# A change to a kernel

A Trainium2 kernel in raw Bass. Each change is traced through the code before it is run; then its result is given, and at the end why.

## The inputs

From the reference program:

~~~python
D_MODEL = 1024
BATCH = 1
SEQ = 512
DEPTH = 2
MIX_WIDTH = D_MODEL
MLA_WIDTH = D_MODEL // 2
SGU_WIDTH = D_MODEL // 4
POOL_WIDTH = D_MODEL // 4
MLA_HEADS = 4
V_HEAD = MLA_WIDTH // MLA_HEADS
QK_NOPE = 64
QK_ROPE = 32
QK_HEAD = QK_NOPE + QK_ROPE
Q_LORA = D_MODEL // 4
KV_LORA = D_MODEL // 8
ROPE_THETA = 10000.0
Q_BLOCK = 128
SGU_HEADS = 4
SGU_HEAD_DIM = SGU_WIDTH // SGU_HEADS
CHUNK = 128
POOL_WINDOWS = (2, 4, 8, 16)
POOL_GROUPS = len(POOL_WINDOWS)
POOL_GROUP_DIM = POOL_WIDTH // POOL_GROUPS
IN_WIDTH = Q_LORA + KV_LORA + QK_ROPE + 2 * SGU_WIDTH + POOL_WIDTH
FFN_HIDDEN = -(-8 * D_MODEL // (3 * 256)) * 256
EPS = 1e-6
N_MIXERS = 3
PLE_DIM = 256
D_FF = 4 * D_MODEL
RMS_EPS = 1e-6
SC_WIDTH = 3
ATTN_HEAD_DIM = 128
ATTN_HEADS_PER_GROUP = D_MODEL // ATTN_HEAD_DIM
DILATED_PATTERNS = ((128, 1), (512, 4), (2048, 16))
N_ATTN_GROUPS = len(DILATED_PATTERNS)
ROPE_THETA_2 = 500000.0
ROPE_DIM = ATTN_HEAD_DIM // 4
D_RNN = 1280
N_LRU_BLOCKS = 10
def setup_inputs(seed=0):
    out = dict(first_inputs(seed))
    for name, value in second_inputs(seed + 1).items():
        if name != "x":
            out[name + "_2"] = value
    return out
def setup_inputs(seed=0):
    import zlib
    import numpy as np
    out = dict(_drawn_inputs(seed))
    spreads = {}
    factors = {'g_mix_norm': 3.517,
     'g_q_lat': 8.0,
     'g_kv_lat': 4.245,
     'g_q_head': 7.304,
     'g_k_head': 7.752,
     'g_sgu_v': 46.781,
     'b_spatial': 34.461,
     'g_out_mla': 19.668,
     'g_out_sgu': 25.855,
     'g_out_pool': 30.512,
     'g_ffn_norm': 6.238,
     'norm_ple_2': 64.0,
     'norm_mix_2': 8.0,
     'norm_mlp_2': 8.0,
     'attn_w_qkv_2': 8.0,
     'attn_w_o_2': 8.0,
     'ple_w_gate_2': 3.58}
    for name, (base, spread) in spreads.items():
        noise = np.random.default_rng([zlib.crc32(name.encode()), seed]).standard_normal(out[name].shape)
        drawn = base * np.exp(spread * noise) if base else spread * noise
        out[name] = __import__('jax').numpy.asarray(drawn.astype(out[name].dtype))
    for name, factor in factors.items():
        out[name] = (out[name] * factor).astype(out[name].dtype)
    return out
~~~

## The kernel

This version passes the check below. Parts that the changes do not touch are left out, as marked.

~~~python
import math
from contextlib import ExitStack, contextmanager
import numpy as np
import concourse.bass as bass
from concourse import mybir
F32 = mybir.dt.float32
F32R = mybir.dt.float32r
BF16 = mybir.dt.bfloat16
I32 = mybir.dt.int32
ACT = mybir.ActivationFunctionType
ALU = mybir.AluOpType
P = 128
# ... lines 13 to 15 left out
Q_LORA, KV_LORA, ROPE = 256, 128, 32
NOPE, QK_HEAD, V_HEAD, HEADS = 64, 96, 128, 4
# ... lines 18 to 27 left out
TOK = T // P
LOW_PIECES = 4
HALF = T // 2
LAST_TILES = [(m, slice(0, T), m) for m in range(6)] + \
    [(m, slice(h * HALF, (h + 1) * HALF), (6 if h == 0 else 0) + m - 6) for h in range(2) for m in (6, 7)]
# ... lines 33 to 37 left out
COLUMN_AT = {name: sum(n for _, n in COLUMNS[:i]) for i, (name, _) in enumerate(COLUMNS)}
N_COLUMNS = sum(n for _, n in COLUMNS)
# ... lines 40 to 90 left out
def two_pi_parts():
    parts, rest = [], 2 * math.pi
    for _ in range(3):
# ... lines 94 to 114 left out
def build(nc, a):
    ctx = ExitStack()
    with ctx:
# ... lines 118 to 134 left out
        ones = sb("ones", [P, P])
# ... lines 136 to 209 left out
        ps = ctx.enter_context(nc.psum_tensor("psum", [P, 8, T], F32))
# ... lines 211 to 219 left out
        piece_landed = [[sem(f"piece_landed{n}_{q}") for q in range(LOW_PIECES)] for n in range(PIECED)]
# ... lines 221 to 223 left out
        x_gained = sem("x_gained")
        ones_set = sem("ones_set")
# ... lines 226 to 299 left out
        def gcol(c, rows=P):
            return cols[0:rows, c:c + 1]
# ... lines 302 to 340 left out
        def _(sp):
            def piece(n, q):
                part = slice(q * SLAB // LOW_PIECES, (q + 1) * SLAB // LOW_PIECES)
# ... lines 344 to 368 left out
            for h in range(2):
                part = slice(h * HALF, (h + 1) * HALF)
# ... lines 371 to 375 left out
        def _(pool):
            pool.memset(ones[:], 1.0).then_inc(ones_set, 1)
# ... lines 378 to 385 left out
            def split_pieces(n):
                s = n % 2
                for q in range(LOW_PIECES):
                    part = slice(q * SLAB // LOW_PIECES, (q + 1) * SLAB // LOW_PIECES)
# ... lines 390 to 397 left out
            def split(s, landed, n):
                pool.wait_ge(stage_landed[s], landed)
                pool.nop(nofuse=True)
                for q in range(LOW_PIECES):
                    part = slice(q * SLAB // LOW_PIECES, (q + 1) * SLAB // LOW_PIECES)
# ... lines 403 to 405 left out
                for q in range(LOW_PIECES):
                    part = slice(q * SLAB // LOW_PIECES, (q + 1) * SLAB // LOW_PIECES)
# ... lines 408 to 443 left out
            def pieces(n, highs, lows):
                s = n % 2
                for q in highs:
                    part = slice(q * SLAB // LOW_PIECES, (q + 1) * SLAB // LOW_PIECES)
# ... lines 448 to 454 left out
                for q in lows:
                    part = slice(q * SLAB // LOW_PIECES, (q + 1) * SLAB // LOW_PIECES)
# ... lines 457 to 500 left out
        def _(pe):
# ... lines 502 to 512 left out
            def take(p, b):
                at_least(pe, drained[b], p.drain[b] + used[b])
                used[b] += 1
# ... lines 516 to 518 left out
            def rms_sum(p):
                take(p, 7)
# ... lines 521 to 523 left out
                pe.matmul(ps[:, 7, :], ones[:], W[:, ACC, :], start=True, stop=True).then_inc(summed, 1)
            def token_sum(p, b, tiles):
                take(p, b)
# ... lines 527 to 529 left out
                for c in range(TOK):
                    last = pe.matmul(ps[:, b, c:c + 1], W[:, ACC, c * P:(c + 1) * P], ones[:, 0:1], start=True, stop=True)
                last.then_inc(summed, 1)
            def spread_norm(p, b):
                take(p, b)
# ... lines 535 to 545 left out
            def first_slab(p, banks):
# ... lines 547 to 549 left out
                for m in range(2):
                    take(p, banks[m])
# ... lines 552 to 561 left out
            def second_slab(p, banks):
                for b in banks:
                    take(p, b)
# ... lines 565 to 573 left out
            def plain_slab(p, j, banks, rh=x_high, rl=x_low_part):
                pe.wait_ge(slab_split, p.slab + j + 1)
                slab_two_tiles((p.slab + j) % 2, banks, lambda b: take(p, b), rh, rl)
            def down(p, j0, slabs, hh, hl, hid0):
                def body(slot, split_at, hid_at, at, first, last):
                    pe.wait_ge(slab_split, split_at)
                    pe.wait_ge(hidden_low, hid_at)
                    for m in range(8):
                        if first:
                            take(p, m)
# ... lines 584 to 617 left out
            def out_projection(p, rh, rl, part_ready):
                j0 = KINDS[p.kind]["slabs"] - 4
                pe.wait_ge(slab_split, p.slab + j0 + 1)
                for ks in (range(0, 6), range(6, 8)):
                    for m in range(2):
                        if ks[0] == 0:
                            take(p, m)
# ... lines 625 to 639 left out
            def conv(p):
# ... lines 641 to 645 left out
                for j in range(6):
                    s = s0 + j
                    pe.wait_ge(slab_split, s + 1)
                    slab_two_tiles(s % 2, (2 * (j % 3), 2 * (j % 3) + 1), lambda b: take(p, b), x_high, x_low_part)
                out_projection(p, tiles(hh2), tiles(hl2), lambda k: pe.wait_ge(hidden_low, p.hidden + k + 1))
            def half_sum(h, squares):
                pe.wait_ge(squares_added, sums[0] + squares)
                for c in range(2):
                    at = h * HALF + c * P
                    last = pe.matmul(ps[:, 2 + h, c:c + 1], W[:, ACC, at:at + P], ones[:, 0:1], start=True, stop=True)
# ... lines 656 to 661 left out
            def last_gates(p):
                s = (p.slab + 4) % 2
                for n, (m, part, b) in enumerate(LAST_TILES[6:]):
                    take(p, b)
                    for k in range(8):
                        if (n, k) == (3, 5):
                            take(p, 2)
                            half_sum(0, 8)
                        last = triple(ps[:, b, part], *blk(s, 2 * k + m - 6), xh[:, k, part], xl[:, k, part], k == 0, k == 7)
                    last.then_inc(last_tile_done, 1)
                half_turn(0)
            def ple(p):
                pe.wait_ge(slab_split, p.slab + 1)
                pe.wait_ge(split_low, split_base_ple(p) + 2)
                s = p.slab % 2
                for m in range(8):
                    take(p, m)
                    for kk in range(2):
                        last = triple(ps[:, m, :], *blk(s, 8 * kk + m), ph[:, kk, :], pl[:, kk, :], kk == 0, kk == 1)
                    last.then_inc(tile_done if m < 7 else slab_done, 1)
                for j in range(4):
                    pe.wait_ge(slab_split, p.slab + 2 + j)
                    if j == 0:
                        take(p, 0)
                        take(p, 1)
                        for k in range(8):
                            pe.wait_ge(x_low, 8 * p.norm + k + 1)
                            for m in range(2):
                                last = triple(ps[:, m, :], *blk((p.slab + 1) % 2, 2 * k + m), xh[:, k, :], xl[:, k, :],
                                              k == 0, k == 7)
                                if k == 7:
                                    last.then_inc(tile_done if m == 0 else slab_done, 1)
                        rms_sum(p)
                        continue
                    if j == 3 and p.layer == 1:
                        last_gates(p)
                        continue
                    for m in range(2):
                        take(p, 2 * j + m)
                        for k in range(8):
                            last = triple(ps[:, 2 * j + m, :], *blk((p.slab + 1 + j) % 2, 2 * k + m), xh[:, k, :], xl[:, k, :],
                                          k == 0, k == 7)
                        last.then_inc(tile_done if m == 0 else slab_done, 1)
            def turn_rstd(p, b):
                take(p, b)
                pe.wait_ge(rstd_ready, p.sums + 1)
                for c in range(TOK):
                    last = pe.transpose(ps[:, b, c * P:(c + 1) * P], rstd[:, c * P:(c + 1) * P], ident[:])
                last.then_inc(rstd_turned, 1)
            narrow = [0]
            def turn_rstd_twice(p, b):
                take(p, b)
                pe.wait_ge(rstd_ready, p.sums + 1)
                for n in range(2 * TOK):
                    src = by_class(rstd[0:64, :])[:, n] if n < TOK else rstd[0:64, (n - TOK) * P:(n - TOK + 1) * P]
                    last = pe.transpose(ps[:, b, n * 64:(n + 1) * 64], src, ident[0:64, 0:64])
                last.then_inc(rstd_turned, 1)
            def narrow_sum(rows, at):
                n = narrow[0]
                pe.wait_ge(narrow_squares, n + 1)
                for c in range(TOK):
                    last = pe.matmul(ps[:, 6, at + c:at + c + 1], W[rows, n % 2, c * P:(c + 1) * P], ones[rows, 0:1],
                                     start=True, stop=True)
                last.then_inc(narrow_summed, 1)
                narrow[0] += 1
            def paired_sum(j):
                n = narrow[0]
                pe.wait_ge(narrow_squares, n + 1)
                sums_of = ps[:, 6, 16 + 2 * TOK * j:16 + 2 * TOK * (j + 1)].rearrange("p (e c) -> p c e", c=TOK)
                for c in range(TOK):
                    last = pe.matmul(sums_of[:, c], W[:, n % 2, c * P:(c + 1) * P], halves[:, 0:2], start=True, stop=True)
                last.then_inc(narrow_summed, 1)
                narrow[0] += 1
            def mix(p):
                L = p.layer
                s0 = p.slab
                first_slab(p, (0, 1))
                if L:
                    plain_slab(p, 1, (2, 3))
                else:
                    second_slab(p, (2, 3))
                    pe.wait_ge(ident_landed, 16)
                turn_rstd(p, 6)
                s = (s0 + 2) % 2
                pe.wait_ge(slab_split, s0 + 3)
                for c in range(TOK):
                    if c % 2 == 0:
# ... lines 749 to 762 stand in the diff
                for h in range(HEADS):
                    take(p, h % 2)
                    for kk in range(2):
                        last = triple(ps[:, h % 2, :], *blk(s, 2 * h + kk), lath[:, kk, :], latl[:, kk, :], kk == 0, kk == 1)
                    last.then_inc(tile_done, 1)
                    if h == 1:
                        take(p, 6)
                    if h >= 1:
                        narrow_sum(slice(0, QK_HEAD), TOK * (h - 1))
                for j in range(HEADS // 2):
                    take(p, 2 + j)
                    triple(ps[:, 2 + j, :], *blk(s, 8 + j), lath[:, 2, :], latl[:, 2, :], True, True).then_inc(tile_done, 1)
                    if j == 0:
                        narrow_sum(slice(0, QK_HEAD), TOK * 3)
                for c in range(TOK):
                    take(p, 4 + c % 2)
                    triple(ps[:, 4 + c % 2, :], lath[:, 2, c * P:(c + 1) * P], latl[:, 2, c * P:(c + 1) * P],
                           wh[:, s, 12 * P:16 * P], wl[:, s, 12 * P:16 * P], True, True) \
                        .then_inc(tile_done if c < 3 else slab_done, 1)
                    if c in (0, 2):
                        paired_sum(c // 2)
                def input_steps(j, steps):
                    slab = s0 + 4 if j >= 2 else s0 + 5
                    for k in steps:
                        if k == 0:
                            if j % 2 == 0:
                                pe.wait_ge(slab_split, slab + 1)
                            take(p, j)
                        last = triple(ps[:, j, :], *blk(slab % 2, 2 * k + j % 2), xh[:, k, :], xl[:, k, :], k == 0, k == 7)
                        if k == 7:
                            last.then_inc(tile_done if j % 2 == 0 else slab_done, 1)
                def spread(h):
                    b = 7 - h % 2
                    pe.wait_ge(factors_ready, L * HEADS + h + 1)
                    take(p, b)
                    for c in range(TOK):
                        last = pe.matmul(ps[0:QK_HEAD, b, c * P:(c + 1) * P], pt1[:, h, c * QK_HEAD:(c + 1) * QK_HEAD], ident[:],
                                         start=True, stop=True)
                    last.then_inc(factors_spread, 1)
                input_steps(2, range(8))
                input_steps(3, range(8))
                for h in range(HEADS):
                    spread(h)
                def gate_products():
                    pe.wait_ge(sgu_norm, L + 1)
                    for f in range(2):
                        take(p, 2 + f)
                        for c in range(TOK):
                            for e in range(2):
                                last = pe.matmul(ps[64 * e:64 * e + 64, 2 + f, c * P:(c + 1) * P],
                                                 vs[:, c, (2 * f + e) * 64:(2 * f + e) * 64 + 64], spat[:, 2 * f + e, :],
                                                 start=True, stop=True)
                        last.then_inc(z_done, 1)
                def pool_products():
                    for f in range(2):
                        take(p, 2 + f)
                        pe.wait_ge(pool_ready, 2 * L + f + 1)
                        for e in range(2):
                            last = pe.matmul(ps[64 * e:64 * e + 64, 2 + f, :], wpool[64 * e:64 * e + 64, f, :],
                                             pin[64 * e:64 * e + 64, f, 16:], start=True, stop=True)
                        last.then_inc(z_done, 1)
                between = {5: pool_products, 7: gate_products, 11: lambda: token_sum(p, 2, 2), 13: lambda: spread_norm(p, 2),
                           14: lambda: token_sum(p, 3, 2)}
                u_pairs = {0: (0, 0), 1: (0, 2), 2: (0, 4), 3: (0, 6), 4: (1, 0), 5: (1, 2), 6: (1, 4), 8: (1, 6)}
                def values(h):
                    r = TOK * h + TOK - 1
                    pe.wait_ge(drained[6 + r % 2], turned_count(p, r))
                    take(p, h % 2)
                    for kb in range(TOK):
                        last = pe.matmul(ps[:, h % 2, kb * P:], vt1[:, kb, h * V_HEAD:(h + 1) * V_HEAD],
                                         pt1[:, kb, kb * P:], start=kb == 0, stop=kb == TOK - 1)
                    last.then_inc(values_done, 1)
                steps = HEADS * TOK
                for t in range(steps + 2):
                    if t < steps:
                        h, i = divmod(t, TOK)
                        b = 4 + t % 2
                        if i == 0:
                            pe.wait_ge(head_ready, L * HEADS + h + 1)
                            fed = 7 - h % 2
                            pe.wait_ge(drained[fed], p.drain[fed] + (2 if fed == 7 else 4) + h // 2)
                        take(p, b)
# ... lines 845 to 853 left out
                    if t >= 2:
# ... lines 855 to 858 left out
                        take(p, b)
# ... lines 860 to 862 left out
                def out_part(m, parts):
                    if parts[0] == 6:
                        if m % 2 == 0:
                            pe.wait_ge(slab_split, s0 + 7 + m // 2)
                        take(p, m)
# ... lines 868 to 948 left out
            def attn(p):
# ... lines 950 to 971 left out
                for batch in range(2):
# ... lines 973 to 988 left out
                    for g in range(GROUPS):
                        for half in range(2):
# ... lines 991 to 998 left out
                            for c in range(TOK):
                                if (g, half, c) == (2, 1, 3):
                                    scores(H0 + 1, 0)
                                    exchange(H0)
                                if half == 0:
                                    take(p, 4 + c)
                                    if batch and g == 0:
                                        if c < 2:
                                            pe.wait_ge(pair_copied[c + 2], H0)
                                        else:
                                            pe.wait_ge(o_copied, H0 - 3 + c)
                                for k in range(4):
                                    kk = 4 * half + k
                                    if g == 0:
                                        la, lb = ah[:, kk, c * P:(c + 1) * P], al[:, kk, c * P:(c + 1) * P]
                                    else:
                                        la, lb = by_class(ah[:, kk, :])[:, c], by_class(al[:, kk, :])[:, c]
                                    last = triple(ps[:, 4 + c, :], la, lb, wh[:, s % 2, k * 512:(k + 1) * 512],
                                                  wl[:, s % 2, k * 512:(k + 1) * 512], kk == 0, kk == 7)
                                if half == 1 and c < 3:
                                    last.then_inc(tile_done, 1)
                            last.then_inc(slab_done, 1)
                    for j in range(BATCH_HEADS):
                        H = H0 + j
                        if j < BATCH_HEADS - 1:
                            if j:
                                scores(H + 1, 0)
                                exchange(H)
                            scores(H + 1, 1)
                            if j:
                                values_pair(H - 1, 2)
                                values_pair(H - 1, 3)
                            scores(H + 1, 2)
                            if j == 0:
                                for b in (4, 5):
                                    pe.wait_ge(drained[b], p.drain[b] + used[b])
                            turn_pair(H, 0)
                            scores(H + 1, 3)
                            turn_pair(H, 1)
                            if j == 0:
                                for b in (6, 7):
                                    pe.wait_ge(drained[b], p.drain[b] + used[b])
                            values_pair(H, 0)
                            turn_pair(H, 2)
                            values_pair(H, 1)
                            turn_pair(H, 3)
                        else:
                            values_pair(H - 1, 2)
                            values_pair(H - 1, 3)
                            exchange(H)
                    H = H0 + BATCH_HEADS - 1
                    slab = s0 + j0 + 18
                    pe.wait_ge(slab_split, slab + 1)
                    pe.wait_ge(tile_masked, TILES * (H + 1))
                    take(p, 0)
                    take(p, 1)
                    if batch == 0:
                        half_slab(slab, 0, attn_high, attn_low, range(8))
                        last_values(H)
                        half_slab(slab, 1, attn_high, attn_low, range(8))
                        pe.wait_ge(stats_used, H + 1)
                    else:
                        rh, rl = tiles(o2h), tiles(o2l)
                        half_slab(slab, 0, rh, rl, range(4), head_split)
                        half_slab(slab, 1, rh, rl, range(4))
                        last_values(H)
                        half_slab(slab, 0, rh, rl, range(4, 7), head_split)
                        half_slab(slab, 1, rh, rl, range(4, 7))
                        half_slab(slab, 0, rh, rl, (7,), head_split)
                        half_slab(slab, 1, rh, rl, (7,))
                        pe.wait_ge(stats_used, H + 1)
                        plain_slab(p, j0 + 19, (2, 3), rh, rl)
                        for b in (0, 1):
                            pe.wait_ge(pair_copied[b + 2], H + 1)
                        plain_slab(p, j0 + 20, (4, 5), rh, rl)
                        pe.wait_ge(o_copied, H + 1)
                        plain_slab(p, j0 + 21, (6, 7), rh, rl)
            def final(p):
                take(p, 3)
                half_sum(1, 10)
# ... lines 1079 to 1084 stand in the diff
                programs[p.kind](p)
        @block.scalar
        def _(act):
            step = Chain(act, act_step)
            state = dict(sq=0, sums=0, landed=0)
            reader = [None, None]
            def load(dst, src):
                act.dma_start(dst, src).then_inc(phase_landed, 16)
                state["landed"] += 16
            def square(src, rows=P, p=None, m=None):
                n = state["sq"]
                if reader[n % 2]:
                    act.wait_ge(*reader[n % 2])
                dst = W[0:rows, SQ[n % 2], :]
                if p is not None:
                    dst, src = operand(p, dst, m)
                act.activation(dst, src, ACT.Square).then_inc(squares_ready, 1)
                state["sq"] += 1
                return n
            added = [0]
            def square_tiles(sources):
                for src in sources:
                    n = square(src)
                    added[0] += 1
                    reader[n % 2] = (squares_added, added[0])
            def root(b, n, rows=P):
                state["sums"] += 1
                act.wait_ge(summed, state["sums"])
                at_least(act, rstd_ready, state["sums"] - 1)
                act.activation(W[0:rows, ROOT, :], ps[0:rows, b, :], ACT.Sqrt, scale=1.0 / n,
                               bias=gcol(COLUMN_AT["eps"], rows)).then_inc(drained[b], 1)
            def norm_square(p, m):
                n = square(None, p=p, m=m)
                added[0] += 1
                reader[n % 2] = (squares_added, added[0])
            def open_first(p):
                for m in range(DT):
                    act.wait_ge(*x_ready(p, None, m))
                    if m % 2:
                        at_least(act, x_low, m - 3)
                        act.activation(ps[:, 6 + m // 2 % 2, :], x[:, m, :], ACT.Copy, scale=gcol(p.gain + m)).then_inc(x_gained, 1)
                    act.activation(xh[:, m, :], x[:, m, :], ACT.Copy, scale=gcol(p.gain + m)).then_inc(x_scaled, 1)
                for m in range(DT):
                    at_least(act, squares_added, m - 1)
                    act.activation(ps[:, 4 + m % 2, :], x[:, m, :], ACT.Square).then_inc(squares_ready, 1)
                    state["sq"] += 1
                    added[0] += 1
                    reader[m % 2] = (squares_added, added[0])
            def open_norm(p, before, first_square):
                for m in range(DT):
                    act.wait_ge(*x_ready(p, before, m))
                    act.activation(xh[:, m, :], x[:, m, :], ACT.Copy, scale=gcol(p.gain + m)).then_inc(x_scaled, 1)
                    if m >= first_square:
                        norm_square(p, m)
            def keep_sum(p, before, m):
                act.wait_ge(*x_ready(p, before, m))
                src, order = summed_tile(p, before, m)
                act.activation(x[:, m, :], ps[:, m, :], ACT.Copy)
                act.activation(order(high_of(p, m)), src, ACT.Copy, scale=gcol(p.gain + m)).then_inc(x_scaled, 1)
            def square_sum(p, m):
                act.wait_ge(x_low, 8 * p.norm + m + 1)
                act.activation(ps[:, m, :], ps[:, m, :], ACT.Square).then_inc(squares_ready, 1)
                n = state["sq"]
                state["sq"] += 1
                added[0] += 1
                reader[n % 2] = (squares_added, added[0])
            def open_psum_norm(p, before):
                for m in range(DT + 1):
                    if m < DT:
                        keep_sum(p, before, m)
                    if m >= 1:
                        square_sum(p, m - 1)
            def split_tile(dst, src, scale=1.0):
                act.activation(dst, src, ACT.Copy, scale=scale).then_inc(split_high, 1)
            def ffn(p):
                def pair(i, f0):
                    for m in range(2):
                        act.wait_ge(drained[m], i + (p.drain[m] + 1))
                        act.activation(W[:, 4 + m, :], W[:, m, :], ACT.Silu).then_inc(act_fn, 1)
                    for m in range(2):
# ... lines 1165 to 1195 left out
            def last_gates(p):
                for n, (m, part, b) in enumerate(LAST_TILES):
# ... lines 1198 to 1229 left out
            def narrow_square(src, rows):
                n = nsq[0]
                at_least(act, narrow_summed, n - 1)
                act.activation(W[rows, n % 2, :], src, ACT.Square).then_inc(narrow_squares, 1)
# ... lines 1234 to 1237 left out
            def mix(p):
# ... lines 1239 to 1241 left out
                every, rot = slice(0, P), slice(64, 96)
# ... lines 1243 to 1266 left out
                rows = slice(0, QK_HEAD)
                for h in range(HEADS):
                    act.wait_ge(tile_done, t0 + h + 1)
                    narrow_square(ps[rows, h % 2, :], rows)
                    gain = COLUMN_AT["q_head"] + L
                    act.activation(qk1[rows, 2 * h, :], ps[rows, h % 2, :], ACT.Copy, scale=cols[rows, gain:gain + 1]) \
                        .then_inc(drained[h % 2], 1)
                for j in range(HEADS // 2):
# ... lines 1275 to 1277 left out
                    for e in range(2):
                        half = slice(NOPE * e, NOPE * (e + 1))
# ... lines 1280 to 1335 left out
            def split_after(p, n, dsts, srcs):
                for k, (dst, src) in enumerate(zip(dsts, srcs)):
# ... lines 1338 to 1395 left out
            act.activation(stat[:, 0:1], ones[:, 0:1], ACT.Square)
# ... lines 1397 to 1422 left out
        def _(dve):
# ... lines 1424 to 1577 left out
            def last_gates(p, following, run, fn0):
# ... lines 1579 to 1584 left out
                def results(h, tiles):
                    part = slice(h * HALF, (h + 1) * HALF)
# ... lines 1587 to 1602 left out
                for n, (m, part, b) in enumerate(LAST_TILES):
# ... lines 1604 to 1648 left out
            def rotate(tile, r0, signal):
                rows = slice(r0, r0 + ROPE)
                step(dve.stream_shuffle(W[rows, RSH, :], tile[rows, :], [(i + 16) % 32 for i in range(32)]))
                step(tt(W[rows, RSH, :], W[rows, RSH, :], rope[rows, 1, :], ALU.mult))
                step(tt(tile[rows, :], tile[rows, :], rope[rows, 0, :], ALU.mult))
                tt(tile[rows, :], W[rows, RSH, :], tile[rows, :], ALU.add).then_inc(signal, 1)
# ... lines 1655 to 1659 left out
            def apply(tile, gain, rs, n_signal=scaled):
                rows = tile.shape[0]
                return dve.scalar_tensor_tensor(out=tile, in0=tile, scalar=cols[0:rows, gain:gain + 1], in1=rs,
                                                op0=ALU.mult, op1=ALU.mult)
            def mix(p):
# ... lines 1665 to 1789 left out
                def scale_out(b, tiles, gain):
                    dve.wait_ge(norm_spread, 3 * L + b - 1)
                    for n, tile in enumerate(tiles):
# ... lines 1793 to 1797 left out
                def low_out(first, k0, tiles):
                    for n, tile in enumerate(tiles):
# ... lines 1800 to 1845 left out
            def attn(p):
                d = p.drain
                rows = slice(0, ROPE)
                scratch = [(W[rows, 6, :], W[rows, 7, :]), (probs[rows, 0, 0:T], probs[rows, 0, T:2 * T])]
# ... lines 1850 to 1858 left out
                def evict(part, n, b, scr, drained_at):
                    straight, crossed = scr
                    tile, rotated = qk2[:, 12 * part + n, :], qk2[rows, 12 * part + n, :]
# ... lines 1862 to 1868 left out
                    scaled_by(straight, ps[rows, b, :], rope[rows, 0, :])
                    dve.stream_shuffle(crossed, ps[rows, b, :], turned)
                    scaled_by(kept(tile), came(ps[:, b, :]), came(rstd[:])).then_inc(drained[b], 1)
                    dve.wait_ge(drained[b], drained_at)
                    step(scaled_by(crossed, crossed, rope[rows, 1, :]))
# ... lines 1874 to 1915 left out
                for e in range(2):
                    step(tt(rope[rows, e, :], rope[rows, e, :], rstd[rows, :], ALU.mult))
# ... lines 1918 to 2001 left out
def weight_stream(i):
# ... lines 2003 to 2022 left out
    def mlp(l):
        s = []
        for half in range(2):
            c = slice(half * 2048, (half + 1) * 2048)
# ... lines 2027 to 2045 left out
def columns(i):
# ... lines 2047 to 2066 left out
    return np.concatenate([parts[name] for name, _ in COLUMNS], 1)
# ... lines 2068 to 2074 left out
    eye, nothing = np.eye(32, dtype=np.float32), np.zeros((P, 32), np.float32)
# ... lines 2076 to 2103 left out
~~~

## The check

Each version is built for the chip and then run in the instruction-level simulator with its race detector on. The run must end, and the outputs must be finite and agree with the reference within bounds. A version can fail by a data race, a semaphore race, a deadlock, NaN or inf, wrong values, a read of memory that it has not written, or a refusal by the build. The simulator fills memory that was never written with NaN and refuses most reads of bytes that still belong to an earlier tile.

## Change 1, to the kernel above

~~~diff
--- before.py
+++ after.py
@@ -749,14 +749,16 @@
                         take(p, 4 + c // 2)
                     out = ps[:, 4 + c // 2, (c % 2) * 256:(c % 2) * 256 + 256]
                     for k in range(8):
+                        if c == 1 and k % 3 == 0:
+                            if k == 0:
+                                take(p, 6)
+                            narrow_sum(slice(0, P), TOK * (k // 3))
                         ha, la = xh[:, k, c * P:(c + 1) * P], xl[:, k, c * P:(c + 1) * P]
                         hb, lb = wh[:, s, k * 256:(k + 1) * 256], wl[:, s, k * 256:(k + 1) * 256]
                         last = triple(out, ha, la, hb, lb, k == 0, k == 7)
                     last.then_inc(tile_done if c < 3 else slab_done, 1)
-                    if c == 0:
-                        take(p, 6)
-                        for n, rows in enumerate([slice(0, P), slice(0, P), slice(0, P), slice(64, 96)]):
-                            narrow_sum(rows, TOK * n)
+                    if c == 1:
+                        narrow_sum(slice(64, 96), TOK * 3)
                 s = (s0 + 3) % 2
                 pe.wait_ge(slab_split, s0 + 4)
                 pe.wait_ge(split_low, split_base_mix(p) + 3)
@@ -1079,6 +1081,8 @@
                 half_turn(1)
             pe.wait_ge(ones_set, 1)
             pe.wait_ge(halves_set, 4)
+            for _ in range(18):
+                pe.matmul(ps[:, 6, 0:P], ones[:], ones[:], start=True, stop=True)
             programs = dict(mix=mix, ffn=ffn, conv=conv, mlp=mlp, ple=ple, attn=attn, final=final)
             for p in PHASES:
                 start_phase(p)
~~~

### Trace

1. Hunk one, in `mix` on the tensor engine: the block after c == 0 (`take(p, 6)` plus four `narrow_sum` calls) is removed. Now `take(p, 6)` and three sums sit inside c == 1, at k = 0, 3, 6, and the fourth sum, rows 64 to 96, follows c == 1. It touches bank 6, W slots n % 2, `narrow_squares`, `narrow_summed`. Hunk two: 18 matmuls `ps[:, 6, 0:P]` from `ones`, after the waits on `ones_set` and `halves_set`, before the first phase, with no increment.

2. Moved sums, arguments: k = 0 gives TOK * 0 = 0, k = 3 gives 4, k = 6 gives 8, and the last gives 12, with TOK = 512 / 128 = 4. These equal the old n = 0..3. Columns 0 to 15 of bank 6 are covered as before, ahead of the paired sums at 16.

3. Does a sum break the open accumulation of c == 1? That group is `ps[:, 4, 256:512]`, k == 0 starting and k == 7 stopping. The sums start in bank 6. The Trainium skill's PSUM page says that a starting matmul clears bits only in its own 2 KiB bank and the quadrants written. Bank 4 keeps its bits, so the group survives.

4. Can the moved waits close a cycle? `narrow_sum` waits `narrow_squares` n + 1. The scalar engine's square n needs `narrow_summed` at n - 1: square 0 and 1 need nothing new, square 2 needs one sum, square 3 needs two. In layer 0, sum 0 runs at k = 0, sum 1 at k = 3, sum 2 at k = 6, and square 3 only needs sums 0 and 1. Sum 3 comes after the last product of c == 1. Rows match slabs already finished by `first_slab` and `second_slab`. The exact waits before these four squares are left out; from what is printed, no square waits for its own sum or a later one.

5. `take(p, 6)`: `turn_rstd(p, 6)` takes bank 6 first, then this take, then the one at h == 1. The order of `used[6]` is unchanged, and the take still precedes the first sum at c == 1, k == 0. The first three sums finish before c == 1's `tile_done`, the fourth after it. A reader can use `narrow_summed` to see them, and its count per mix is unchanged.

6. Operands of hunk two: `ones` is `sb("ones", [P, P])`, filled by `pool.memset(ones[:], 1.0).then_inc(ones_set, 1)`, and the wait for 1 stands ahead. The output is 128 fp32 columns, inside one bank, and each matmul starts and stops alone. Values are a finite 128. The operands are legal and written.

7. Who else uses bank 6 at that time? The scalar engine's `open_first` has, for odd m, `act.activation(ps[:, 6 + m // 2 % 2, :], x[:, m, :], ACT.Copy, ...).then_inc(x_gained, 1)`. By hand: m = 1 gives 6 + 0 = 6; m = 3 gives 7; m = 5 gives 6 + 2 % 2 = 6; m = 7 gives 7. So bank 6 is written over its full 512 columns twice while the first norm opens. The increment `x_gained` hands these bytes to another consumer, whose line is left out.

8. Is the scalar write ordered with the 18 matmuls? Before m = 1, it waits `*x_ready(p, None, 1)`, the arrival of x, and `at_least(act, x_low, -2)`, which is trivially met. The matmuls carry no `then_inc`, so no semaphore can report their completion before the first phase's own later matmuls. In the other direction, the tensor engine waits `ones_set` and `halves_set` at 4, set-up events, neither tied to `x_gained` or `x_low`. There is no `take` before the 18 matmuls either, and `take` would only count drains.

9. Could a later matmul order it? The first real product needs the split x, which needs `x_scaled` and `x_low`, hence follows the scalar writes. That orders the old first use of bank 6, not these warm-up ones. The pair of writes overlaps on columns 0 to 127 in all quadrants. The skill's PSUM page adds that a tensor write and a scalar write in one bank and quadrant at once raise a collision.

10. Forecast: the moved sums close on bank separation and the square counts. The warm-up products in bank 6 are unordered against `open_first`'s writes for m = 1 and m = 5, on every schedule. If they land late, the gained x is also overwritten by 128, but the unordered access is met first. A data race is expected.

Verdict before the run: it fails with a data race (chance of passing: 5 in 100).

### Result

The version failed with a data race.

~~~text
PsumBankConflict: PSUM bank conflict (core 0): Activation WRITE(psum) and the earlier PE WRITE(psum) both use PSUM bank 6, partitions 0-31, and nothing orders them: the earlier instruction is PE instruction #17 and engine Activation is only synchronized with PE instructions through #0.
Prior Instruction I-668 :  PE Matmult out=[dt.float32@psum_set+3072:[[4096, 128], [1, 128]]] in=[dt.float32@ones_set:[[128, 128], [1, 128]], dt.float32@ones_set:[[128, 128], [1, 128]]] start_tensor_calc=True stop_tensor_calc=True tile_size=(128, 128) tile_position=(0, 0) 
Current Instruction I-8533 : ACT Activation wait:S[x_landed1]>=16 out=[dt.float32@psum_set+3072:[[4096, 128], [1, 512]]] in=[dt.float32@x_res_set+512:[[4096, 128], [1, 512]], 0, dt.float32@cols_sb_set+1:[[148, 128], [1, 1]], 0] func=ActivationFunctionType.Copy  update:S[x_gained]++1
~~~

## Trying a fix

Steps 7 and 8 found it: PE #17 is a warm-up write at offset 3072 = 6 * 512, bank 6; the Activation, waiting only `x_landed1`, is `open_first`'s m = 1 write. The repair needs a bank outside `open_first`'s 4 to 7; bank 0 is first refilled by `first_slab`.

~~~diff
--- before.py
+++ after.py
@@ -1083,5 +1083,5 @@
             pe.wait_ge(halves_set, 4)
             for _ in range(18):
-                pe.matmul(ps[:, 6, 0:P], ones[:], ones[:], start=True, stop=True)
+                pe.matmul(ps[:, 0, 0:P], ones[:], ones[:], start=True, stop=True)
             programs = dict(mix=mix, ffn=ffn, conv=conv, mlp=mlp, ple=ple, attn=attn, final=final)
             for p in PHASES:
~~~

All 18 products now write bank 0, apart from the printed scalar writes to banks 4 to 7. `first_slab` rewrites bank 0 later in the same tensor queue, and its readers likely wait for that product's increment, so they never meet the warm-up values. The risks are an early Vector access to bank 0 in a left-out line, or a fault in the moved sums that the race hid; their arguments and square counts hold. Chance of passing: 88 in 100.

The patched version passed the check.

The run confirms that bank 0 clears the conflict and that the moved sums pass beside it; the patched version was not run on a chip. The patch cures the fault: all 18 products remain, with no wait added and nothing given up. That no other engine touches bank 0 early, and that its readers wait for `first_slab`, was a guess at left-out lines, which the pass bears out. No other printed place needs mending.

## Why change 1 failed

The rule that decides comes from the message and the Trainium skill's PSUM page: two engines that use one bank and quadrant must be ordered. Before the change the tensor engine's first use of bank 6 was `turn_rstd(p, 6)`, which waits for `rstd_ready`. By its name and the order of the scalar code, that comes from the finished norm and so after the writes of `open_first`; the lines that raise it are left out. The page measures scalar writes that are mostly dropped when the two coincide, so a chip is exposed too; whether the timings meet was not run.

The trace in hindsight. Steps 7 and 8 decided it and hold.

Step 4 rested partly on left-out lines, namely the scalar waits before the first squares, and step 9 on the left-out use of `x_low`. Step 9 is also too broad: if `first_slab` waits tile by tile, as the printed `ple` does, its first product needs only the first tile of x and need not follow the scalar writes for m = 1 and m = 5. The old first use of bank 6 is ordered by the wait for `rstd_ready`. The patched version keeps the moved sums of the first hunk, so the doubts of steps 3 to 5 about them are settled for the simulator. The m = 5 pair and the overwritten gained x of step 10 were not reported; the patched version has neither, as its warm-up products leave bank 6.

To carry over. When warm-up matmuls are added ahead of the first phase, list every engine that reads or writes the chosen PSUM bank during the opening, other engines' scratch use included, and find the semaphore that orders each with the new writes.
